# A change to a kernel

A Trainium2 kernel in Tile. Each change is traced through the code before it is run; then its result is given, and at the end why.

## The inputs

From the reference program:

~~~python
D_MODEL = 1024
BATCH = 1
SEQ = 512
DEPTH = 1
NORM_EPS = 1e-6
PLE_DIM = 256
RW_HEADS = 8
RW_HEAD_DIM = 64
RW_WIDTH = RW_HEADS * RW_HEAD_DIM
RW_DECAY_LORA = 64
RW_ICLR_LORA = 64
RW_GATE_LORA = 128
RW_GN_EPS = 64e-5
RW_COLS = 3 * RW_WIDTH + 2 * RW_DECAY_LORA + 2 * RW_ICLR_LORA + RW_GATE_LORA
MLA_HEADS = 8
MLA_NOPE_DIM = 64
MLA_ROPE_DIM = 32
MLA_V_DIM = 64
MLA_QK_DIM = MLA_NOPE_DIM + MLA_ROPE_DIM
MLA_Q_RANK = 256
MLA_KV_RANK = 128
MLA_COLS = MLA_Q_RANK + MLA_KV_RANK + MLA_ROPE_DIM
MLA_WIDTH = MLA_HEADS * MLA_V_DIM
ROPE_THETA = 10000.0
Q_BLOCK = 128
N_BRANCHES = 2
GATE_COLS = N_BRANCHES * D_MODEL
IN_COLS = RW_COLS + MLA_COLS + GATE_COLS
PEER_HEADS = 8
PEER_N_KEYS = 128
PEER_N_EXPERTS = PEER_N_KEYS * PEER_N_KEYS
PEER_TOPK = 16
PEER_QUERY_DIM = 256
PEER_HALF = PEER_QUERY_DIM // 2
TOKEN_BLOCK = 128
kernel_name = 'hybrid_rwkv7_mla_peer_block'
~~~

The reference program's inputs, by name, type and shape:

~~~text
x: float32 [1, 512, 1024]
p: float32 [1, 1, 512, 256]
positions: int32 [1, 512]
g_mix: float32 [1, 1024]
w_in: float32 [1, 1024, 4384]
rw_mu: float32 [1, 1920]
rw_w0: float32 [1, 2, 512]
rw_w2: float32 [1, 2, 64, 512]
rw_a0: float32 [1, 2, 512]
rw_a2: float32 [1, 2, 64, 512]
rw_g2: float32 [1, 128, 512]
rw_k_k: float32 [1, 512]
rw_k_a: float32 [1, 512]
rw_r_k: float32 [1, 512]
rw_gn_w: float32 [1, 512]
rw_gn_b: float32 [1, 512]
mla_g_qa: float32 [1, 256]
mla_w_qup: float32 [1, 256, 768]
mla_g_kva: float32 [1, 128]
mla_w_kvup: float32 [1, 128, 1024]
w_br_rwkv: float32 [1, 512, 1024]
w_br_mla: float32 [1, 512, 1024]
w_out: float32 [1, 1024, 1024]
g_ffn: float32 [1, 1024]
peer_w_q: float32 [1, 1024, 2048]
peer_sub_keys: float32 [1, 8, 2, 128, 128]
peer_u: float32 [1, 16384, 1024]
peer_v: float32 [1, 16384, 1024]
g_ple: float32 [1, 1024]
w_ple_gate: float32 [1, 1024, 1024]
w_ple_proj: float32 [1, 256, 1024]
g_final: float32 [1024]
~~~

## The kernel

This version passes the check below. Parts that the changes do not touch are left out, as marked.

~~~python
import itertools
import math
import numpy as np
import concourse.bass as bass
import concourse.tile as tile
from concourse import mybir
import concourse._compat as _compat
def _quiet(msg, *args, **kwargs):
    pass
_compat.warn_once_per_call_stack = _quiet
_compat.log.warn_once_per_call_stack = _quiet
F32 = mybir.dt.float32
F32R = mybir.dt.float32r
F16 = mybir.dt.float16
I32 = mybir.dt.int32
U32 = mybir.dt.uint32
AF = mybir.ActivationFunctionType
OP = mybir.AluOpType
AX = mybir.AxisListType
PSUM = bass.MemoryType.PSUM
DRAM = bass.MemoryType.DRAM
T, D = 512, 1024
NEXP = 16384
C0 = math.exp(-0.5)
_VEC = [("g_mix", 8), ("mu", 15), ("w0", 8), ("a0", 8), ("k_k", 4), ("k_a", 4), ("r_k", 4),
# ... lines 26 to 30 left out
NVEC = _o
def host_layout(x, p, positions, g_mix, w_in, rw_mu, rw_w0, rw_w2, rw_a0, rw_a2, rw_g2,
# ... lines 33 to 36 left out
    A = {}
# ... lines 38 to 47 left out
    vec = {"g_mix": cols(g_mix[0]), "mu": cols(rw_mu[0]), "w0": cols(rw_w0[0].reshape(-1)),
# ... lines 49 to 51 left out
           "inv": np.tile(inv, 8)[:, None]}
# ... lines 53 to 72 left out
    A["w_pg"] = c(w_ple_gate[0].reshape(8, 128, 1024))
    A["w_pp"] = c(w_ple_proj[0].reshape(2, 128, 1024))
    A["g_ple"] = c(g_ple)
    A["g_fin"] = c(g_final.reshape(1, 1024))
# ... lines 77 to 79 left out
def drive(main, fill):
    for need in main:
        while need > 0:
            got = next(fill, None)
            if got is None:
                break
            need -= got
def phase1(nc, tc, A, dbg):
    s = K()
    pool = tc.alloc_tile_pool
    s.const = const = pool(name="const", bufs=1)
    s.W = W = pool(name="w", bufs=2)
    s.WX, s.nw = None, 0
    vec = const.tile([128, NVEC], F32, name="vec")
    nc.sync.dma_start(vec, A["vecs"])
    s.V = V = lambda n, i: vec[:, VOFF[n] + i:VOFF[n] + i + 1]
    def wload(src, pl=None):
        raw = (pl or s.W).tile([128, 8, 128], F32, name="wraw", bufs=RAWB if pl else 3)
        nc.sync.dma_start(raw, src)
        s.nw += 1
        pl = pl or (s.WX if s.WX and s.nw % 3 == 0 else s.W)
        hi = pl.tile([128, 8, 128], F32R, name="whi")
        lo = pl.tile([128, 8, 128], F32R, name="wlo")
        nc.scalar.activation(hi, raw, AF.Copy)
        nc.vector.tensor_sub(lo, raw, hi.bitcast(F32))
        return hi, lo
    s.wload = wload
    def mm3(out, hi, lo, xh, xl, ks):
        n = len(ks)
        for i, (kw, kx) in enumerate(ks):
            nc.tensor.matmul(out, hi[:, kw], xh[:, kx], start=(i == 0), stop=False)
            nc.tensor.matmul(out, hi[:, kw], xl[:, kx], start=False, stop=False)
            nc.tensor.matmul(out, lo[:, kw], xh[:, kx], start=False, stop=(i == n - 1))
    s.mm3 = mm3
    def split(hi, lo, src):
        nc.scalar.activation(hi, src, AF.Copy)
        nc.vector.tensor_sub(lo, src, hi.bitcast(F32))
    s.split = split
    ones = const.tile([128, 128], F32, name="ones")
    nc.vector.memset(ones, 1.0)
    it = const.tile([128, 128], I32, name="it")
    nc.gpsimd.iota(it, pattern=[[1, 128]], base=0, channel_multiplier=-1)
    itf = const.tile([128, 128], F32, name="itf")
    nc.vector.tensor_copy(itf, it)
    s.ident = ident = const.tile([128, 128], F32, name="ident")
    nc.vector.tensor_scalar(ident, itf, 0.0, None, op0=OP.is_equal)
    mask = const.tile([128, 2, 64], F32, name="mask")
# ... lines 127 to 130 left out
    head2 = const.tile([128, 2], F32, name="head2")
    same = const.tile([128, 128], F32, name="same")
# ... lines 133 to 138 left out
    same64 = const.tile([128, 128], F32, name="same64")
# ... lines 140 to 142 left out
    def mm_tile(shape=(128, 512), tag="mm"):
        return (ppc if tag in "cu" else pp).tile(list(shape), F32, name=tag, tag=tag, bufs=1 if tag == "u" else None)
    s.mm_tile = mm_tile
    def col_sums(ps, sq, ind, first, last):
        for tb in range(4):
            nc.tensor.matmul(ps[:, tb], sq[:, tb * 128:tb * 128 + 128], ind, start=first and tb == 0,
                             stop=last and tb == 3)
    def rsqrt(dst, src, scale, eps, pl, tag):
        sh = list(src.shape)
        m = pl.tile(sh, F32, name=tag + "m", tag=tag + "m", bufs=2)
        r = pl.tile(sh, F32, name=tag + "r", tag=tag + "r", bufs=2)
        t = pl.tile(sh, F32, name=tag + "t", tag=tag + "t", bufs=2)
        nc.vector.tensor_scalar(m, src, scale, eps, op0=OP.mult, op1=OP.add)
        nc.scalar.activation(r, m, AF.Sqrt)
        nc.vector.reciprocal(r, r)
        nc.vector.tensor_mul(t, r, r)
        nc.vector.tensor_mul(t, t, m)
        nc.vector.tensor_scalar(t, t, -0.5, 1.5, op0=OP.mult, op1=OP.add)
        nc.vector.tensor_mul(dst, r, t)
    s.rsqrt = rsqrt
    def spread(ps, r, k, pl=None, tag="spr"):
        if k > 1:
            w = pl.tile([128, 4, k, 128 // k], F32, name="spr", tag=tag)
            nc.vector.tensor_copy(w, r[:, :, :, None].to_broadcast([128, 4, k, 128 // k]))
        for tb in range(4):
            lhs = r[:, tb].to_broadcast([128, 128]) if k == 1 else w[:, tb].rearrange("p k c -> p (k c)")
            nc.tensor.matmul(ps[:, tb * 128:tb * 128 + 128], lhs, ident, start=True, stop=True)
    s.BIG = XN = pool(name="xn", bufs=1, side="right")
    xh = XN.tile([128, 8, T], F32R, name="xh")
    xl = XN.tile([128, 8, T], F32R, name="xl")
    def norm_sum(ps, x, c, pl):
        sq = pl.tile([128, T], F32, name="sq")
        nc.scalar.activation(sq, x, AF.Square)
        col_sums(ps, sq, ones[:, 0:1], c == 0, c == 7)
    def norm_split(ps, src, gname, h, l, pl, keep=None):
        r = pl.tile([128, 4, 1], F32, name="rs")
        rsqrt(r, ps, 1.0 / D, 1e-6, pl, "ns")
        pr = s.mm_tile()
        spread(pr, r, 1)
        for c in range(8):
            xn = pl.tile([128, T], F32, name="xnt")
            nc.vector.scalar_tensor_tensor(xn, src[:, c], V(gname, c), pr, op0=OP.mult, op1=OP.mult)
            split(h[:, c], l[:, c], xn)
            if keep:
                keep(c, xn)
    s.norm_split = norm_split
    X0 = pool(name="x0", bufs=2)
    xT = X0.tile([128, 8, T], F32, name="xT", bufs=1)
    for c in range(8):
        nc.sync.dma_start(xT[:, c], A["xT"][:, c])
    ps = mm_tile((128, 4, 1))
# ... lines 194 to 197 left out
    def uchunk(oc, tag="mm"):
        hi, lo = wload(A["w_in"][oc])
        ps = mm_tile(tag=tag)
        mm3(ps, hi, lo, xh, xl, [(k, k) for k in range(8)])
        return ps
    UNS = 5200
    s.gdram = gdram = pool(name="gd", bufs=1, space=DRAM)
    gates_d = gdram.tile([16, 128, T], F32, name="gates_d")
    pk_d = gdram.tile([8, 128, 4096], F32, name="pk_d")
    v_d = gdram.tile([128, 8, 8, 64], F32, name="v_d")
    x_d = gdram.tile([128, 2, 32, 32], F32, name="x_d")
    xt_d = gdram.tile([128, 32, 32], F32, name="xt_d")
    MU = pool(name="mu", bufs=2)
    cqn = MU.tile([128, 3, T], F32, name="cqn", bufs=1)
    krs = MU.tile([64, T], F32, name="krs", bufs=1)
    R = pool(name="rw", bufs=1)
    WC = R.tile([128, 2, 4, 8], F32, name="wc")
    bonus = R.tile([128, 4, T], F32, name="bonus")
    lg = R.tile([128, T], F32, name="lg")
    Oa = R.tile([128, 4, T], F32, name="Oa")
    def prep():
        P = pool(name="prep", bufs=2)
        lw = P.tile([128, T], F32, name="lw", bufs=1)
        la = P.tile([128, T], F32, name="la", bufs=1)
        omu = P.tile([128, 15], F32, name="omu", bufs=1)
        hmu = P.tile([128, 15], F32, name="hmu", bufs=1)
# ... lines 224 to 226 left out
        oka = P.tile([128, 4], F32, name="oka", bufs=1)
        nc.vector.tensor_scalar(oka, vec[:, VOFF["k_a"]:VOFF["k_a"] + 4], -1.0, 1.0, op0=OP.mult, op1=OP.add)
        w2 = P.tile([128, 512], F32, name="w2", bufs=1)
        nc.gpsimd.dma_start(w2, A["w2"])
        a2 = P.tile([128, 512], F32, name="a2", bufs=1)
        nc.gpsimd.dma_start(a2, A["a2"])
        upad = [P.tile([128, T + 2], F32, name=f"upad{i}", bufs=1) for i in range(2)]
# ... lines 234 to 237 left out
        def shifted(oc, dst):
            ps = uchunk(oc)
            u = upad[cnt[0] % 2]
            cnt[0] += 1
            nc.scalar.activation(u[:, 1:T + 1], ps, AF.Copy, scale=hmu[:, oc:oc + 1])
            t = P.tile([128, T], F32, name="sht")
            nc.vector.tensor_add(t, u[:, 0:T], u[:, 2:T + 2])
            nc.vector.scalar_tensor_tensor(dst, ps, omu[:, oc:oc + 1], t, op0=OP.mult, op1=OP.add)
        reset = P.tile([128, 8, 64], F32, name="reset", bufs=1)
# ... lines 247 to 250 left out
        B = {}
        def new(name, key, shape=(128, T), bufs=2):
            B[key] = P.tile(list(shape), F32, name=name, bufs=bufs)
            return B[key]
        def u_k(c):
            kS = new("kS", ("k", c))
            kk = new("kk", ("kk", c))
            shifted(4 + c, kS)
            nc.scalar.mul(kk, kS, V("k_k", c))
            sq = P.tile([128, T], F32, name="sht")
            nc.scalar.activation(sq, kk, AF.Square)
            B["sq", c] = sq
        def k_norm(c):
# ... lines 264 to 266 left out
            n2 = P.tile([128, 4, 2], F32, name="n2")
            rn = P.tile([128, 4, 2], F32, name="rn")
            tn = P.tile([128, 4, 2], F32, name="tn")
# ... lines 270 to 281 left out
        def u_r(c):
            shifted(c, new("rS", ("r", c)))
        def u_v(c):
            shifted(8 + c, new("vS", ("v", c)))
        def w_a(c, d):
# ... lines 287 to 289 left out
            sg = P.tile([128, T], F32, name="sg", bufs=1)
# ... lines 291 to 295 left out
            L = P.tile([128, T], F32, name="L", bufs=1)
            nc.vector.tensor_tensor_scan(L, reset.rearrange("p c t -> p (c t)"), sg, 0.0, op0=OP.mult, op1=OP.add)
            E = new("E", ("E", c, d), (128, 8, 65))
# ... lines 299 to 303 left out
        def abkr(c, d):
            bi, ki = (0, 1) if d == 0 else (1, 0)
            BK = new("bk", ("bk", c, d), (128, 8, 2, 64))
            AR = new("ar", ("ar", c, d), (128, 8, 2, 64))
# ... lines 308 to 310 left out
            nb = P.tile([128, T], F32, name="nb", bufs=1)
# ... lines 312 to 314 left out
            kd = P.tile([128, T], F32, name="kd", bufs=1)
# ... lines 316 to 325 left out
        def gram(c, d):
            AR = B["ar", c, d]
            BKf = B["bk", c, d].rearrange("p c a t -> p c (a t)")
            for q in range(2):
                sl = slice(q * 64, q * 64 + 64)
                gm = P.tile([128, 8, 128], F32, name="gm")
# ... lines 332 to 342 left out
        def bkt_(c, d):
            BKf = B["bk", c, d].rearrange("p c a t -> p c (a t)")
            bkt = P.tile([128, 8, 128], F32, name="bkt", bufs=1)
            for half in range(2):
                pt = mm_tile((128, 4, 128), tag="c")
                for i in range(4):
                    nc.tensor.transpose(pt[:, i], BKf[:, half * 4 + i], ident)
                nc.scalar.activation(bkt[:, half * 4:half * 4 + 4], pt, AF.Copy)
            o = 2048 + (d * 4 + c) * 128
            nc.gpsimd.dma_start(pk_d[:, :, o:o + 128].rearrange("k s t -> s k t"), bkt)
        def v_t(c):
            vS = B["v", c]
            vRS = P.tile([128, 8, 2, 64], F32, name="vRS", bufs=1)
            nc.vector.tensor_copy(vRS[:, :, 0], vS[:, ::-1].rearrange("p (c t) -> p c t", t=64))
            nc.gpsimd.tensor_copy(vRS[:, :, 1], vS.rearrange("p (c t) -> p c t", t=64))
            vtok = P.tile([128, 8, 128], F32, name="vtok", bufs=1)
# ... lines 359 to 365 left out
            t = P.tile([128, T], F32, name="sht")
# ... lines 367 to 402 left out
    def inverse():
        UX = CH.tile([128, 2, 2, 32, 32], F32, name="UX", bufs=1)
        U, X = UX[:, 0], UX[:, 1]
        tmp = CH.tile([128, 2, 256], F32, name="xtmp", tag="sw", bufs=1)
# ... lines 407 to 421 left out
        XTt = CH.tile([128, 32, 32], F32, name="XTt", tag="yv")
# ... lines 423 to 425 left out
    def others():
# ... lines 427 to 432 left out
        for i in range(3):
            sq = MU.tile([128, T], F32, name="gt")
            nc.scalar.activation(sq, cqn[:, i], AF.Square, scale=1.0 / 16 if i < 2 else 1.0 / math.sqrt(128.0))
            col_sums(pss[:, i // 2], sq, ones[:, 0:1], i == 0, i == 2)
        rs = MU.tile([128, 2, 4, 1], F32, name="rs")
        rsqrt(rs, pss, 1.0, 1e-6, MU, "mr")
        ps = uchunk(18, "s")
# ... lines 440 to 447 left out
    def gates(i0, i1):
        for i in range(i0, i1):
            ps = uchunk(19 + i, "s")
            gt = MU.tile([128, T], F32, name="gt")
            nc.scalar.activation(gt, ps, AF.Sigmoid)
            nc.sync.dma_start(gates_d[i], gt)
            yield UNS
    YM = pool(name="ym", bufs=1, side="right")
    ymla = YM.tile([128, 4, T], F32, name="ymla")
    oth = itertools.chain(others(), gates(0, NG))
    drive(prep(), oth)
    for _ in oth:
        pass
    CH = pool(name="ch", bufs=2)
    M = pool(name="mla", bufs=2, side="right")
    def chain():
        xtv = xt_d.rearrange("(d h c) r k -> d h c r k", d=2, h=8)
        xv = x_d.rearrange("(d h c) b r k -> d c b r h k", d=2, h=8)
        XS = [CH.tile([128, 8, 64], F32, name=f"Xs{i}", bufs=1) for i in range(2)]
        for x in XS:
            nc.gpsimd.memset(x, 0.0)
        S = CH.tile([128, 8, 64], F32, name="S")
        nc.vector.memset(S, 0.0)
        wc = CH.tile([128, 4, 2, 8], F32, name="wcd", bufs=1)
# ... lines 472 to 475 left out
        L = {}
        def load(cc):
            pk = s.BIG.tile([128, 4096], F32, name="pk", tag="xh" if cc % 2 == 0 else "xl")
            nc.gpsimd.dma_start(pk, pk_d[cc])
            yv = CH.tile([128, 2, 8, 64], F32, name="yv")
            nc.gpsimd.dma_start(yv[64:128, 0], v_d[64:128, cc])
            nc.gpsimd.dma_start(yv[0:64, 1], v_d[0:64, cc])
            Xt = CH.tile([128, 8, 32], F32, name="Xt")
            for d in range(2):
                nc.gpsimd.dma_start(Xt[d * 64:d * 64 + 32], xtv[d, :, cc].rearrange("h r k -> r h k"))
                for b in range(2):
                    r0 = d * 64 + b * 32
                    nc.sync.dma_start(XS[cc % 2][r0:r0 + 32, :, b * 32:b * 32 + 32], xv[d, cc, b])
            L[cc] = (pk[:, 0:2048].rearrange("p (d h t) -> p d h t", d=2, h=8),
                     pk[:, 2048:3072].rearrange("p (d c t) -> p d c t", d=2, c=4),
                     pk[:, 3072:4096].rearrange("p (h a t) -> p h a t", h=8, a=2), yv, Xt)
        def pre1(cc):
# ... lines 493 to 498 left out
            ax = CH.tile([128, 8, 32], F32, name="ax")
# ... lines 500 to 505 left out
            zv = CH.tile([128, 8, 64], F32, name="zv")
            nc.scalar.activation(zv, pzv, AF.Copy)
            L[cc] += (ax, zv)
        def pre2(cc):
            ax = L[cc][5]
            px = mm_tile((128, 8, 32), tag="c")
            Xs = XS[cc % 2]
            for h in range(8):
                for o in (0, 64):
                    nc.tensor.matmul(px[o:o + 32, h], ax[o + 32:o + 64, h], Xs[o + 32:o + 64, h, 32:64],
                                     start=True, stop=True)
            for o in (0, 64):
                nc.vector.tensor_copy(Xs[o:o + 32, :, 32:64], px[o:o + 32])
# ... lines 519 to 525 left out
        for cc in range(8):
# ... lines 527 to 529 left out
            else:
# ... lines 531 to 534 left out
                z = CH.tile([128, 8, 64], F32, name="z")
# ... lines 536 to 543 left out
            if cc < 7:
                sw = CH.tile([128, 8, 64], F32, name="sw", bufs=1)
# ... lines 546 to 548 left out
            if cc < 7:
# ... lines 550 to 555 left out
                Sn = CH.tile([128, 8, 64], F32, name="S")
# ... lines 557 to 578 left out
            if cc < 7:
                S = Sn
        if dbg:
            nc.sync.dma_start(dbg["oa"], Oa)
        g2 = CH.tile([128, 512], F32, name="g2", tag="sw", bufs=1)
        nc.gpsimd.dma_start(g2, A["g2"])
        yield 2000
        for c in range(4):
# ... lines 587 to 589 left out
            sq = CH.tile([128, T], F32, name="gsq", tag="zv")
# ... lines 591 to 595 left out
            for c in (c - 1, c):
                ps = mm_tile((128, 4, 2), tag="c")
                col_sums(ps, L["sq", c], head2, True, True)
                rstd = CH.tile([128, 4, 2], F32, name="rstd")
# ... lines 600 to 612 left out
    def attn():
        wkv = M.tile([128, 2, 512], F32, name="wkv", bufs=1)
        nc.sync.dma_start(wkv, A["wkv"])
        posi = M.tile([128, T], I32, name="posi", tag="qh")
        nc.sync.dma_start(posi, A["pos"].to_broadcast([128, T]))
        ang = M.tile([128, T], F32, name="ang", tag="kh")
        nc.vector.tensor_copy(ang, posi)
        nc.vector.tensor_scalar(ang, ang, V("inv", 0), None, op0=OP.mult)
        nn = M.tile([128, T], F32, name="nn", tag="rt", bufs=1)
# ... lines 622 to 629 left out
        cosT = M.tile([128, T], F32, name="cosT", bufs=1)
        sinT = M.tile([128, T], F32, name="sinT", bufs=1)
# ... lines 632 to 635 left out
        sgn = M.tile([128, 1], F32, name="sgn", bufs=1)
        pid = M.tile([128, 1], I32, name="pid", bufs=1)
# ... lines 638 to 642 left out
        krt = M.tile([128, T], F32, name="krt", bufs=1)
        kr2 = M.tile([128, T], F32, name="kr2", tag="rt", bufs=1)
# ... lines 645 to 647 left out
        vt = M.tile([128, 4, 512], F32, name="vt", bufs=1)
# ... lines 649 to 653 left out
        YT = {}
        sc_ = 96.0 ** -0.5
        QK, EU = {}, {}
        def proj(h):
            wq = M.tile([128, 2, 128], F32, name="wq")
# ... lines 659 to 662 left out
            qh = M.tile([128, T], F32, name="qh")
            kh = M.tile([128, T], F32, name="kh")
            rt = M.tile([128, T], F32, name="rt", bufs=1)
# ... lines 666 to 674 left out
        def score(n):
            h, qb = divmod(n, 4)
            qh, kh = QK[h]
            ps = mm_tile(tag="s")
            nc.tensor.matmul(ps, qh[0:96, qb * 128:qb * 128 + 128], kh[0:96], start=True, stop=True)
            mx = M.tile([128, 4], F32, name="mx", bufs=6)
            nc.vector.tensor_reduce(mx[:, 0:1], ps, axis=AX.X, op=OP.max)
            nc.vector.tensor_scalar(mx[:, 1:2], mx[:, 0:1], -sc_, None, op0=OP.mult)
            e = M.tile([128, T], F32, name="e", bufs=EB)
            nc.scalar.activation(e, ps, AF.Exp, scale=sc_, bias=mx[:, 1:2], accum_out=mx[:, 2:3])
            nc.vector.reciprocal(mx[:, 3:4], mx[:, 2:3])
            EU[n] = e, mx
        def trans(n):
            e, mx = EU[n]
            pt = mm_tile((128, 4, 128), tag="mm")
            for kb in range(4):
                nc.tensor.transpose(pt[:, kb], e[:, kb * 128:kb * 128 + 128], ident)
            eT = M.tile([128, 4, 128], F32, name="eT", bufs=EB)
            if n % 2:
                nc.scalar.activation(eT, pt, AF.Copy)
            else:
                nc.vector.tensor_copy(eT, pt)
            EU[n] = eT, mx
        def pv(n):
# ... lines 699 to 703 left out
            if n % 8 == 0:
                YT[h // 2] = M.tile([128, 4, 128], F32, name="yt")
# ... lines 706 to 732 left out
    for _ in rest:
        pass
    M.release()
    def wbr(b):
        for j in range(4):
            hi, lo = wload(A["w_br"][b * 4 + j])
            for o in range(2):
                oc = j * 2 + o
                ps = mm_tile(tag="mm")
                mm3(ps, hi, lo, yh, yl, [(o * 4 + k, k) for k in range(4)])
                gt = HM.tile([128, T], F32, name="gt")
                nc.gpsimd.dma_start(gt, gates_d[b * 8 + oc])
                yield oc, ps, gt
    HM = pool(name="hm", bufs=2, side="right")
    mp = HM.tile([128, 8, T], F32, name="mp", bufs=1)
    yh = HM.tile([128, 4, T], F32R, name="yh", bufs=1)
    yl = HM.tile([128, 4, T], F32R, name="yl", bufs=1)
    for i in range(4):
        split(yh[:, i], yl[:, i], ymla[:, i])
    for oc, ps, gt in wbr(1):
# ... lines 753 to 755 left out
    s.x1T = x1T = s.BIG.tile([128, 8, T], F32, name="x1T", tag="xl")
    nc.sync.dma_start(x1T, A["xT"])
    H = pool(name="mrg", bufs=2)
    yh = H.tile([128, 4, T], F32R, name="yh", bufs=1)
    yl = H.tile([128, 4, T], F32R, name="yl", bufs=1)
    for i in range(4):
        split(yh[:, i], yl[:, i], Oa[:, i])
    mh = s.BIG.tile([128, 8, T], F32R, name="mh", tag="xh")
    ml = H.tile([128, 8, T], F32R, name="ml", bufs=1)
    for oc, ps, gt in wbr(0):
# ... lines 766 to 769 left out
    for oc in range(8):
        hi, lo = wload(A["w_out"][oc])
        ps = mm_tile()
        mm3(ps, hi, lo, mh, ml, [(k, k) for k in range(8)])
        nc.vector.tensor_add(x1T[:, oc], x1T[:, oc], ps)
        norm_sum(s.nsum, x1T[:, oc], oc, H)
    H.release()
    R.release()
    MU.release()
    HM.release()
    YM.release()
    if dbg:
        nc.sync.dma_start(dbg["x1T"], x1T)
    s.pp = pp
    s.hh = s.BIG.tile([128, 8, T], F32R, name="hh", tag="xh")
    return s
NG = 4
EB = 2
NEG = -3.0e38
GS = 32768.0
NDT = 384
CW, CN = 48, 70
RAWB = 3
PF = 3
ROWS = 3
G0 = 40
LEAD = 5
NA = 4
NS = 84
def phase2(nc, tc, s, A, out, dbg):
    pool = tc.alloc_tile_pool
    V, ident, split = s.V, s.ident, s.split
    BF = mybir.dt.bfloat16
    C2 = pool(name="c2", bufs=1, side="right")
    x1_d = s.gdram.tile([4, 128, D], F32, name="x1_d")
    h2t = C2.tile([128, D], F32, name="h2t")
    gate3 = C2.tile([128, 128], F32, name="gate3")
    e3 = C2.tile([128, 128], I32, name="e3")
    acc = C2.tile([128, D], F32, name="acc")
    pre = C2.tile([128, 128], F32, name="pre")
    def gather(table, hk):
        r = C2.tile([128, D], F32, name="row", bufs=ROWS)
        nc.gpsimd.indirect_dma_start(out=r, out_offset=None, in_=table,
                                     in_offset=bass.IndirectOffsetOnAxis(ap=e3[:, hk:hk + 1], axis=0))
        return r
    def g_unit(u):
        if u < 128:
            r = gather(A["u"], u)
            nc.vector.scalar_tensor_tensor(r, r, 1.0, h2t, op0=OP.mult, op1=OP.mult, accum_out=pre[:, u:u + 1])
            if u == 127:
                nc.scalar.activation(pre, pre, AF.Gelu)
                nc.vector.tensor_mul(pre, pre, gate3)
        elif u < 256:
            u -= 128
            r = gather(A["v"], u)
            if u == 0:
                nc.vector.tensor_scalar(acc, r, pre[:, 0:1], None, op0=OP.mult)
            else:
                nc.vector.scalar_tensor_tensor(acc, r, pre[:, u:u + 1], acc, op0=OP.mult, op1=OP.add)
    HN = pool(name="hn", bufs=1, side="right")
    hh = s.hh
    hl = HN.tile([128, 8, T], F32R, name="hl")
    PA = pool(name="pa", bufs=2, space=PSUM, side="right")
    PB = {"q": pool(name="pq", bufs=2, space=PSUM, side="right")}
    def pb(shape, tag):
        return PB[tag].tile(list(shape), F32, name=tag, tag=tag)
    s.mm_tile = lambda shape=(128, 512): pb(shape, "q")
    N2 = pool(name="n2", bufs=2)
    def keep(c, xn):
        if c % 4 == 0:
            s.pk = pb((128, 512), "q")
        nc.tensor.transpose(s.pk[:, c % 4 * 128:c % 4 * 128 + 128], xn[:, 384:512], ident)
        if c % 4 == 3:
            nc.scalar.activation(h2t[:, (c - 3) * 128:(c + 1) * 128], s.pk, AF.Copy)
    s.norm_split(s.nsum, s.x1T, "g_ffn", hh, hl, N2, keep)
    for tb in range(4):
        xt = N2.tile([128, D], F32, name="x1t")
        for half in range(2):
# ... lines 848 to 852 left out
    N2.release()
    s.pp.release()
    PB["g"] = pool(name="pg", bufs=4, space=PSUM)
    s.WX = pool(name="wx", bufs=1)
    GA = pool(name="ga", bufs=NA)
    RT = pool(name="rt", bufs=2)
    sv = RT.tile([128, 4, 16, 16], F32, name="sv", bufs=1)
    si = RT.tile([128, 4, 16, 16], U32, name="si", bufs=1)
    pT = [RT.tile([128, NDT], F16, name=f"pT{i}", bufs=1) for i in range(4)]
    io8 = RT.tile([128, 128, 8], F16, name="io8", bufs=1)
    nc.gpsimd.iota(io8, pattern=[[1, 128], [0, 8]], base=0, channel_multiplier=0, allow_small_or_imprecise_dtypes=True)
    io16 = RT.tile([128, 16, 16, 8], BF, name="io16", bufs=1)
    nc.gpsimd.iota(io16, pattern=[[1, 16], [0, 128]], base=0, channel_multiplier=0, allow_small_or_imprecise_dtypes=True)
    cands = [RT.tile([128, 8, CN], F32, name=f"cand{i}", bufs=1) for i in range(2)]
    for x in cands:
        nc.gpsimd.memset(x, NEG)
    def acts():
        for i in range(128):
            hi, lo = s.wload(A["uT"][i])
            pa = PA.tile([128, NDT], F32, name="pa")
# ... lines 873 to 877 left out
            ga = GA.tile([128, 12, 32], F32, name="gs", bufs=2) if spill else GA.tile([128, 12, 32], F32, name="ga")
# ... lines 879 to 883 left out
    GAT = []
    act = acts()
    s.gd = s.gdram.tile([12, 128, 128, 32], F32, name="gd")
    ga_d = s.gdram.tile([NS, 128, 12, 32], F32, name="ga_d")
    def routing():
        RW = pool(name="rw", bufs=2)
        sk = RW.tile([128, 16, 128], F32, name="sk", bufs=1)
        nc.sync.dma_start(sk, A["skT"])
        q_ = {}
        def scores(hc):
# ... lines 894 to 897 left out
            sc = RW.tile([128, 4, 128], F32, name="sc")
# ... lines 899 to 906 left out
        for hc in range(16):
# ... lines 908 to 910 left out
            qT = RW.tile([128, T], F32, name="qT")
# ... lines 912 to 918 left out
        OH = pool(name="oh", bufs=2)
        def pick(tb):
# ... lines 921 to 928 left out
            top = OH.tile([128, 8, 16], F32, name="top")
            pos = OH.tile([128, 8, 16], U32, name="pos")
# ... lines 931 to 937 left out
            ab = OH.tile([128, 2, 16, 8], BF, name="ab")
            t = OH.tile([128, 4, 128], F32, name="abt", bufs=1)
            u = OH.tile([128, 2, 2, 128], F32, name="abu", bufs=1)
            ti = OH.tile([128, 3, 128], U32, name="abi", bufs=1)
# ... lines 942 to 958 left out
            ij = OH.tile([128, 2, 16, 8], F32, name="ij")
            for c in range(2):
                lst = OH.tile([128, 16, 8], BF, name="lst")
                nc.vector.tensor_copy(lst, si[:, tb].rearrange("p (h c) k -> p c k h", c=2)[:, c])
                oh = OH.tile([128, 16, 16, 8], BF, name="ohr", bufs=1)
# ... lines 964 to 968 left out
            ge = OH.tile([128, 8, 16], F32, name="ge")
            zs = OH.tile([128, 8], F32, name="zs")
# ... lines 971 to 974 left out
            gt = (gate3 if tb == 3 else OH.tile([128, 128], F32, name="gtk")).rearrange("p (k h) -> p k h", h=8)
# ... lines 976 to 978 left out
        def group(b):
            st = OH.tile([128, 128, 32], F32, name="st")
            for t8 in range(4):
                t0 = b * 32 + t8 * 8
                sh = [128, 128, 8]
                oj, oi, oh, ol = (OH.tile(sh, F16, name=n) for n in ("oj", "oi", "ohi", "olo"))
# ... lines 985 to 999 left out
        ei, ej, _ = pick(3)
        nc.vector.scalar_tensor_tensor(e3, ei, 128.0, ej, op0=OP.mult, op1=OP.add)
        for tb in range(3):
# ... lines 1003 to 1017 left out
    def limited():
        for x in act:
            yield x
            if len(GAT) >= NA + NS:
                return
    lim = limited()
    drive(routing(), lim)
    for _ in lim:
# ... lines 1026 to 1029 left out
    PO = pool(name="po", bufs=1, space=PSUM)
    x1t = s.x1T.rearrange("p c t -> p (c t)").rearrange("p (b d) -> p b d", b=4)
    nc.sync.dma_start(x1t, x1_d.rearrange("b p d -> p b d"))
    po = [PO.tile([128, 2, 512], F32, name=f"po{i}") for i in range(3)]
    E = pool(name="ex", bufs=2)
    def rms(x, name, pl):
        sq = pl.tile([128, D], F32, name="sq", bufs=1)
        ss = pl.tile([128, 1], F32, name=name + "s")
        r = pl.tile([128, 1], F32, name=name + "q")
        nc.scalar.activation(sq, x, AF.Square, accum_out=ss)
        s.rsqrt(r, ss, 1.0 / D, 1e-6, pl, name)
        return r
    def final(tbs, F, z, tr):
        n = len(tbs) * 128
        gp = F.tile([128, D], F32, name="gp", bufs=1)
        nc.sync.dma_start(gp, A["g_ple"].to_broadcast([128, D]))
        gf = F.tile([128, D], F32, name="gf", bufs=1)
        nc.sync.dma_start(gf, A["g_fin"].to_broadcast([128, D]))
        praw = F.tile([128, 2, n], F32, name="praw", bufs=1)
        nc.sync.dma_start(praw, A["pT"][:, :, tbs[0] * 128:tbs[0] * 128 + n])
        ph = F.tile([128, 2, n], F32R, name="ph", bufs=1)
        pl = F.tile([128, 2, n], F32R, name="pl", bufs=1)
        split(ph, pl, praw)
        xh = F.tile([128, 8, n], F32R, name="xgh", bufs=1)
        xl = F.tile([128, 8, n], F32R, name="xgl", bufs=1)
        for j, tb in enumerate(tbs):
            x2 = x1t[:, tb]
            r = rms(x2, "fa", F)
            xg = F.tile([128, D], F32, name="xg")
            nc.vector.scalar_tensor_tensor(xg, x2, r, gp, op0=OP.mult, op1=OP.mult)
            for half in range(2):
                pt = tr()
                for i in range(4):
                    k = half * 4 + i
                    nc.tensor.transpose(pt[:, i * 128:i * 128 + 128], xg[:, k * 128:k * 128 + 128], ident)
                ks = slice(half * 4, half * 4 + 4)
                pt = pt.rearrange("p (k t) -> p k t", k=4)
                split(xh[:, ks, j * 128:j * 128 + 128], xl[:, ks, j * 128:j * 128 + 128], pt)
            yield 0
        zt = [[z(j, half) for half in range(2)] for j in range(len(tbs))]
        flat = lambda x: x.rearrange("p k c -> p (k c)")
        for k in range(8):
            wh, wl = s.wload(A["w_pg"][k].rearrange("p (k c) -> p k c", k=8))
            for j in range(len(tbs)):
                js = slice(j * 128, j * 128 + 128)
                for x, w in ((xh, wh), (xh, wl), (xl, wh)):
                    for half in range(2):
                        nc.tensor.matmul(zt[j][half], x[:, k, js], flat(w)[:, half * 512:half * 512 + 512],
                                         start=(k == 0 and x is xh and w is wh), stop=(k == 7 and x is xl))
            yield 0
        wp = [s.wload(A["w_pp"][k].rearrange("p (k c) -> p k c", k=8)) for k in range(2)]
        for j, tb in enumerate(tbs):
            js = slice(j * 128, j * 128 + 128)
            x3 = F.tile([128, D], F32, name="x3")
            for half in range(2):
                hs = slice(half * 512, half * 512 + 512)
                sg = F.tile([128, 512], F32, name="sg")
                nc.scalar.activation(sg, zt[j][half], AF.Sigmoid)
                pq = tr() if len(tbs) > 1 else zt[j][half]
                for k in range(2):
                    wh, wl = wp[k]
                    nc.tensor.matmul(pq, ph[:, k, js], flat(wh)[:, hs], start=(k == 0), stop=False)
                    nc.tensor.matmul(pq, ph[:, k, js], flat(wl)[:, hs], start=False, stop=False)
                    nc.tensor.matmul(pq, pl[:, k, js], flat(wh)[:, hs], start=False, stop=(k == 1))
                nc.vector.tensor_mul(sg, sg, pq)
                nc.vector.tensor_add(x3[:, hs], x1t[:, tb, hs], sg)
            r = rms(x3, "fb", F)
            nc.vector.scalar_tensor_tensor(x3, x3, r, gf, op0=OP.mult, op1=OP.mult)
            nc.gpsimd.dma_start(out[0, tb * 128:tb * 128 + 128], x3)
            yield 0
    NL = 120
    nu = 0
    last = None
    group4 = lambda a, b: [list(range(i, i + 4)) for i in range(a, b, 4)]
    order, fresh, wait = group4(0, NA), group4(NA + NS, 128), group4(NA, NA + NS)
    nf, nw = len(fresh), (NL - NA) // 4 - len(fresh)
    for k in range(nf + nw):
        order.append(fresh.pop(0) if (nf - len(fresh)) * (nf + nw) <= k * nf else wait.pop(0))
    order = sum(order + wait, [])
    G4 = {}
    def load(n):
        if n >= 128:
            return
        i = order[n]
        if i % 4 == 0:
            g4 = G4[i // 4] = E.tile([128, 12, 4, 32], F32, name="g4", bufs=3)
            nc.sync.dma_start(g4.rearrange("p b i t -> p b (i t)"),
                              s.gd[:, :, i:i + 4].rearrange("b j i t -> j b (i t)"))
        if NA <= i < NA + NS:
            GAT[i] = E.tile([128, 12, 32], F32, name="gl", bufs=PF + 1)
            nc.sync.dma_start(GAT[i], ga_d[i - NA])
    for n in range(PF):
        load(n)
    for n, i in enumerate(order):
        if n == NL:
# ... lines 1125 to 1127 left out
            F3 = pool(name="f3", bufs=1, side="right")
            nc.vector.tensor_add(x1t[:, 3], x1t[:, 3], acc)
            last = final([3], F3, lambda j, h: PA.tile([128, 512], F32, name="pa"),
                         lambda: PA.tile([128, 512], F32, name="pa"))
        if last:
            next(last, None)
# ... lines 1134 to 1139 left out
        wh = E.tile([128, NDT], F32R, name="wh")
        wl = E.tile([128, NDT], F32R, name="wl")
        split(wh, wl, ga.rearrange("p b t -> p (b t)"))
        vh, vl = s.wload(A["v"][i * 128:i * 128 + 128].rearrange("p (k c) -> p k c", k=8), E)
        vh = vh.rearrange("p k c -> p (k c)")
        vl = vl.rearrange("p k c -> p (k c)")
        for tb in range(3):
            ts = slice(tb * 128, tb * 128 + 128)
            for w, v in ((wh, vh), (wh, vl), (wl, vh)):
                for half in range(2):
                    hs = slice(half * 512, half * 512 + 512)
                    nc.tensor.matmul(po[tb][:, half], w[:, ts], v[:, hs],
                                     start=(n == 0 and w is wh and v is vh), stop=(n == 127 and w is wl))
# ... lines 1153 to 1155 left out
    for _ in last:
        pass
# ... lines 1158 to 1161 left out
    s.WX = None
    F = pool(name="fin", bufs=2)
    for tb in range(3):
        for half in range(2):
            xs = x1t[:, tb, half * 512:half * 512 + 512]
            nc.vector.tensor_add(xs, xs, po[tb][:, half])
    if dbg:
        nc.sync.dma_start(dbg["x2"].rearrange("(b p) d -> p b d", p=128), x1t)
    for _ in final([0, 1, 2], F, lambda j, h: po[j][:, h], lambda: PA.tile([128, 512], F32, name="pa")):
        pass
    F.release()
# ... lines 1173 to 1179 left out
def kernel(**inputs):
# ... lines 1181 to 1184 left out
    A = {n: nc.dram_tensor("in_" + n, a.shape, mybir.dt.from_np(a.dtype), kind="ExternalInput").ap()
         for n, a in arrays.items()}
    out = nc.dram_tensor("out_0", (1, T, D), F32, kind="ExternalOutput").ap()
# ... lines 1188 to 1193 left out
~~~

## The check

Each version is built for the chip and then run in the instruction-level simulator with its race detector on. The run must end, and the outputs must be finite and agree with the reference within bounds. A version can fail by a data race, a semaphore race, a deadlock, NaN or inf, wrong values, a read of memory that it has not written, or a refusal by the build. The simulator fills memory that was never written with NaN and refuses most reads of bytes that still belong to an earlier tile. Tile gives a tile its slot at its first write; tiles of one tag take their slots in the order in which the code first writes them, while other ready work may be reordered; a deadlock over slots is found when the kernel is built. The race detector takes semaphore waits and drains, with what follows from them, as order. Queue order serves between TensorE's matmuls and transposes, except in the row-tile case below; on another engine it does not order a compute instruction's write after an earlier compute instruction's read, whatever the distance. It also counts as data races, when nothing orders them, two engines on one PSUM bank and 32-partition quadrant, reads included; two matmuls from different row tiles of one tiling mode into one bank and quadrant; and two Pool instructions in which different Q7 cores both read or both write the same 16 partitions, the cores being counted from each operand's start partition. A wait on an engine's compute instruction covers its earlier compute instructions. Most reads of SBUF or PSUM bytes last written under another tensor's name are refused, padding included.

## Change 1, to the kernel above

~~~diff
--- before.py
+++ after.py
@@ -70,7 +70,7 @@
     A["uT"] = c(peer_u[0].reshape(128, 128, 8, 128).transpose(0, 3, 2, 1))
     A["u"] = c(peer_u[0])
     A["v"] = c(peer_v[0])
-    A["w_pg"] = c(w_ple_gate[0].reshape(8, 128, 1024))
+    A["w_pg"] = c(w_ple_gate[0].reshape(4, 2, 128, 2, 512).transpose(3, 0, 2, 1, 4).reshape(8, 128, 1024))
     A["w_pp"] = c(w_ple_proj[0].reshape(2, 128, 1024))
     A["g_ple"] = c(g_ple)
     A["g_fin"] = c(g_final.reshape(1, 1024))
@@ -89,17 +89,17 @@
     pool = tc.alloc_tile_pool
     s.const = const = pool(name="const", bufs=1)
     s.W = W = pool(name="w", bufs=2)
-    s.WX, s.nw = None, 0
+    s.WX, s.E, s.nw = None, 0, 0
     vec = const.tile([128, NVEC], F32, name="vec")
     nc.sync.dma_start(vec, A["vecs"])
     s.V = V = lambda n, i: vec[:, VOFF[n] + i:VOFF[n] + i + 1]
-    def wload(src, pl=None):
-        raw = (pl or s.W).tile([128, 8, 128], F32, name="wraw", bufs=RAWB if pl else 3)
+    def wload(src, pl=None, row=False):
+        raw = (pl if pl is s.E else s.W).tile([128, 8, 128], F32, name="wraw", bufs=RAWB if pl is s.E else 3)
         nc.sync.dma_start(raw, src)
         s.nw += 1
         pl = pl or (s.WX if s.WX and s.nw % 3 == 0 else s.W)
-        hi = pl.tile([128, 8, 128], F32R, name="whi")
-        lo = pl.tile([128, 8, 128], F32R, name="wlo")
+        hi = pl.tile([128, 8, 128], F32R, name="whi", **(dict(tag="row", bufs=ROWS) if row else {}))
+        lo = pl.tile([128, 8, 128], F32R, name="wlo", **(dict(tag="row", bufs=ROWS) if row else {}))
         nc.scalar.activation(hi, raw, AF.Copy)
         nc.vector.tensor_sub(lo, raw, hi.bitcast(F32))
         return hi, lo
@@ -755,6 +755,13 @@
     ppc.release()
     s.x1T = x1T = s.BIG.tile([128, 8, T], F32, name="x1T", tag="xl")
     nc.sync.dma_start(x1T, A["xT"])
+    PL = pool(name="ple", bufs=2)
+    praw = W.tile([128, 8, 128], F32, name="wraw", bufs=3)
+    nc.sync.dma_start(praw, A["pT"].rearrange("p a (b t) -> p (a b) t", t=128))
+    plh = PL.tile([128, 8, 128], F32R, name="ph", bufs=1)
+    pll = PL.tile([128, 8, 128], F32R, name="pl", bufs=1)
+    split(plh, pll, praw)
+    pw = [wload(A["w_pp"][k].rearrange("p (k c) -> p k c", k=8), PL) for k in range(2)]
     H = pool(name="mrg", bufs=2)
     yh = H.tile([128, 4, T], F32R, name="yh", bufs=1)
     yl = H.tile([128, 4, T], F32R, name="yl", bufs=1)
@@ -774,10 +781,23 @@
         nc.vector.tensor_add(x1T[:, oc], x1T[:, oc], ps)
         norm_sum(s.nsum, x1T[:, oc], oc, H)
     H.release()
-    R.release()
-    MU.release()
     HM.release()
     YM.release()
+    s.pp_d = gdram.tile([4, 128, D], F32, name="pp_d")
+    flat = lambda x: x.rearrange("p k c -> p (k c)")
+    for tb in range(4):
+        for half in range(2):
+            ps = mm_tile()
+            hs = slice(half * 512, half * 512 + 512)
+            for k in range(2):
+                (wh, wl), kt = pw[k], k * 4 + tb
+                nc.tensor.matmul(ps, plh[:, kt], flat(wh)[:, hs], start=(k == 0), stop=False)
+                nc.tensor.matmul(ps, plh[:, kt], flat(wl)[:, hs], start=False, stop=False)
+                nc.tensor.matmul(ps, pll[:, kt], flat(wh)[:, hs], start=False, stop=(k == 1))
+            st = PL.tile([128, T], F32, name="pst")
+            nc.scalar.activation(st, ps, AF.Copy)
+            nc.gpsimd.dma_start(s.pp_d[tb, :, hs], st)
+    s.left = [PL, R, MU]
     if dbg:
         nc.sync.dma_start(dbg["x1T"], x1T)
     s.pp = pp
@@ -850,7 +870,8 @@
                 nc.tensor.transpose(pt[:, i * 128:i * 128 + 128], s.x1T[:, half * 4 + i, tb * 128:tb * 128 + 128], ident)
             nc.scalar.activation(xt[:, half * 512:half * 512 + 512], pt, AF.Copy)
         nc.gpsimd.dma_start(x1_d[tb], xt)
-    N2.release()
+    for x in [N2] + s.left:
+        x.release()
     s.pp.release()
     PB["g"] = pool(name="pg", bufs=4, space=PSUM)
     s.WX = pool(name="wx", bufs=1)
@@ -1031,75 +1052,74 @@
     x1t = s.x1T.rearrange("p c t -> p (c t)").rearrange("p (b d) -> p b d", b=4)
     nc.sync.dma_start(x1t, x1_d.rearrange("b p d -> p b d"))
     po = [PO.tile([128, 2, 512], F32, name=f"po{i}") for i in range(3)]
-    E = pool(name="ex", bufs=2)
-    def rms(x, name, pl):
-        sq = pl.tile([128, D], F32, name="sq", bufs=1)
-        ss = pl.tile([128, 1], F32, name=name + "s")
-        r = pl.tile([128, 1], F32, name=name + "q")
-        nc.scalar.activation(sq, x, AF.Square, accum_out=ss)
-        s.rsqrt(r, ss, 1.0 / D, 1e-6, pl, name)
-        return r
-    def final(tbs, F, z, tr):
-        n = len(tbs) * 128
-        gp = F.tile([128, D], F32, name="gp", bufs=1)
-        nc.sync.dma_start(gp, A["g_ple"].to_broadcast([128, D]))
-        gf = F.tile([128, D], F32, name="gf", bufs=1)
-        nc.sync.dma_start(gf, A["g_fin"].to_broadcast([128, D]))
-        praw = F.tile([128, 2, n], F32, name="praw", bufs=1)
-        nc.sync.dma_start(praw, A["pT"][:, :, tbs[0] * 128:tbs[0] * 128 + n])
-        ph = F.tile([128, 2, n], F32R, name="ph", bufs=1)
-        pl = F.tile([128, 2, n], F32R, name="pl", bufs=1)
-        split(ph, pl, praw)
-        xh = F.tile([128, 8, n], F32R, name="xgh", bufs=1)
-        xl = F.tile([128, 8, n], F32R, name="xgl", bufs=1)
-        for j, tb in enumerate(tbs):
-            x2 = x1t[:, tb]
-            r = rms(x2, "fa", F)
-            xg = F.tile([128, D], F32, name="xg")
-            nc.vector.scalar_tensor_tensor(xg, x2, r, gp, op0=OP.mult, op1=OP.mult)
-            for half in range(2):
-                pt = tr()
-                for i in range(4):
-                    k = half * 4 + i
-                    nc.tensor.transpose(pt[:, i * 128:i * 128 + 128], xg[:, k * 128:k * 128 + 128], ident)
-                ks = slice(half * 4, half * 4 + 4)
-                pt = pt.rearrange("p (k t) -> p k t", k=4)
-                split(xh[:, ks, j * 128:j * 128 + 128], xl[:, ks, j * 128:j * 128 + 128], pt)
+    s.E = E = pool(name="ex", bufs=2)
+    flat = lambda x: x.rearrange("p k c -> p (k c)")
+    tr = lambda: PA.tile([128, 512], F32, name="pa")
+    def ple_in(tb, xh, xl):
+        x2 = x1t[:, tb]
+        ss = F3.tile([128, 1], F32, name="ss")
+        r = F3.tile([128, 1], F32, name="r")
+        nc.scalar.activation(sq, x2, AF.Square, accum_out=ss)
+        s.rsqrt(r, ss, 1.0 / D, 1e-6, F3, "fa")
+        xg = F3.tile([128, D], F32, name="xg")
+        nc.vector.scalar_tensor_tensor(xg, x2, r, gp, op0=OP.mult, op1=OP.mult)
+        for half in range(2):
+            pt = tr()
+            for i in range(4):
+                k = half * 4 + i
+                nc.tensor.transpose(pt[:, i * 128:i * 128 + 128], xg[:, k * 128:k * 128 + 128], ident)
+            ks = slice(half * 4, half * 4 + 4)
+            split(xh[:, ks], xl[:, ks], pt.rearrange("p (k t) -> p k t", k=4))
+    def ple_mm(xs, z):
+        for half in range(2):
+            zt = [z(j, half) for j in range(len(xs))]
+            for kp in range(4):
+                wh, wl = s.wload(A["w_pg"][half * 4 + kp].rearrange("p (k c) -> p k c", k=8))
+                for (xh, xl), zj in zip(xs, zt):
+                    for k in range(2):
+                        ws = slice(k * 512, k * 512 + 512)
+                        for x, w in ((xh, wh), (xh, wl), (xl, wh)):
+                            nc.tensor.matmul(zj, x[:, kp * 2 + k], flat(w)[:, ws],
+                                             start=(kp + k == 0 and x is xh and w is wh), stop=(kp + k == 4 and x is xl))
+                yield half, zt
+    def ple_out(tb, half, z, st):
+        if half == 0:
+            st["p"] = F3.tile([128, D], F32, name="ppt")
+            nc.gpsimd.dma_start(st["p"], s.pp_d[tb])
+            st["ss"] = F3.tile([128, 2], F32, name="fs", bufs=4)
+        hs = slice(half * 512, half * 512 + 512)
+        x3, ss = x1t[:, tb, hs], st["ss"]
+        sg = F3.tile([128, 512], F32, name="sg")
+        nc.scalar.activation(sg, z, AF.Sigmoid)
+        nc.vector.tensor_mul(sg, sg, st["p"][:, hs])
+        nc.vector.tensor_add(x3, x3, sg)
+        nc.scalar.activation(sg, x3, AF.Square, accum_out=ss[:, half:half + 1])
+        m, r, t = (F3.tile([128, 1], F32, name="f" + n, bufs=6) for n in "mrt")
+        if half == 0:
+            nc.vector.tensor_scalar(m, ss[:, 0:1], 1.0 / D, 1e-6, op0=OP.mult, op1=OP.add)
+            st["m"] = m
+            return
+        nc.vector.scalar_tensor_tensor(m, ss[:, 1:2], 1.0 / D, st["m"], op0=OP.mult, op1=OP.add)
+        nc.scalar.activation(r, m, AF.Sqrt)
+        nc.vector.reciprocal(r, r)
+        nc.vector.tensor_mul(t, r, r)
+        nc.vector.tensor_mul(t, t, m)
+        nc.vector.tensor_scalar(t, t, -0.5, 1.5, op0=OP.mult, op1=OP.add)
+        nc.vector.tensor_mul(r, r, t)
+        for h in range(2):
+            hs = slice(h * 512, h * 512 + 512)
+            nc.vector.scalar_tensor_tensor(x1t[:, tb, hs], x1t[:, tb, hs], r, gf[:, hs], op0=OP.mult, op1=OP.mult)
+            (nc.gpsimd, nc.sync)[h].dma_start(out[0, tb * 128:tb * 128 + 128, hs], x1t[:, tb, hs])
+    def ple(tbs, xs, z):
+        sts = [{} for _ in tbs]
+        for n, (half, zt) in enumerate(ple_mm(xs, z)):
+            if n % 4 == 3:
+                for tb, zj, st in zip(tbs, zt, sts):
+                    ple_out(tb, half, zj, st)
             yield 0
-        zt = [[z(j, half) for half in range(2)] for j in range(len(tbs))]
-        flat = lambda x: x.rearrange("p k c -> p (k c)")
-        for k in range(8):
-            wh, wl = s.wload(A["w_pg"][k].rearrange("p (k c) -> p k c", k=8))
-            for j in range(len(tbs)):
-                js = slice(j * 128, j * 128 + 128)
-                for x, w in ((xh, wh), (xh, wl), (xl, wh)):
-                    for half in range(2):
-                        nc.tensor.matmul(zt[j][half], x[:, k, js], flat(w)[:, half * 512:half * 512 + 512],
-                                         start=(k == 0 and x is xh and w is wh), stop=(k == 7 and x is xl))
-            yield 0
-        wp = [s.wload(A["w_pp"][k].rearrange("p (k c) -> p k c", k=8)) for k in range(2)]
-        for j, tb in enumerate(tbs):
-            js = slice(j * 128, j * 128 + 128)
-            x3 = F.tile([128, D], F32, name="x3")
-            for half in range(2):
-                hs = slice(half * 512, half * 512 + 512)
-                sg = F.tile([128, 512], F32, name="sg")
-                nc.scalar.activation(sg, zt[j][half], AF.Sigmoid)
-                pq = tr() if len(tbs) > 1 else zt[j][half]
-                for k in range(2):
-                    wh, wl = wp[k]
-                    nc.tensor.matmul(pq, ph[:, k, js], flat(wh)[:, hs], start=(k == 0), stop=False)
-                    nc.tensor.matmul(pq, ph[:, k, js], flat(wl)[:, hs], start=False, stop=False)
-                    nc.tensor.matmul(pq, pl[:, k, js], flat(wh)[:, hs], start=False, stop=(k == 1))
-                nc.vector.tensor_mul(sg, sg, pq)
-                nc.vector.tensor_add(x3[:, hs], x1t[:, tb, hs], sg)
-            r = rms(x3, "fb", F)
-            nc.vector.scalar_tensor_tensor(x3, x3, r, gf, op0=OP.mult, op1=OP.mult)
-            nc.gpsimd.dma_start(out[0, tb * 128:tb * 128 + 128], x3)
-            yield 0
-    NL = 120
+    NL, LT = 116, 4
     nu = 0
-    last = None
+    last, G = None, []
     group4 = lambda a, b: [list(range(i, i + 4)) for i in range(a, b, 4)]
     order, fresh, wait = group4(0, NA), group4(NA + NS, 128), group4(NA, NA + NS)
     nf, nw = len(fresh), (NL - NA) // 4 - len(fresh)
@@ -1125,51 +1145,65 @@
             while len(GAT) < 128:
                 next(act)
             HN.release()
-            F3 = pool(name="f3", bufs=1, side="right")
+            F3 = pool(name="f3", bufs=2, side="right")
+            gp = F3.tile([128, D], F32, name="gp", bufs=1)
+            nc.sync.dma_start(gp, A["g_ple"].to_broadcast([128, D]))
+            gf = F3.tile([128, D], F32, name="gf", bufs=1)
+            nc.sync.dma_start(gf, A["g_fin"].to_broadcast([128, D]))
+            sq = C2.tile([128, D], F32, name="sq", tag="row", bufs=ROWS)
+            XG = s.BIG.tile([128, 4, 8, 128], F32R, name="xg4", tag="xh")
+            XF = F3.tile([128, 2, 8, 128], F32R, name="xg2", bufs=1)
+            xs = [(XG[:, 2], XG[:, 3]), (XF[:, 0], XF[:, 1]), (XG[:, 0], XG[:, 1])]
             nc.vector.tensor_add(x1t[:, 3], x1t[:, 3], acc)
-            last = final([3], F3, lambda j, h: PA.tile([128, 512], F32, name="pa"),
-                         lambda: PA.tile([128, 512], F32, name="pa"))
-        if last:
-            next(last, None)
+            ple_in(3, *xs[2])
+            last = ple([3], xs[2:], lambda j, h: tr())
+        if last and n > NL:
+            for _ in range(2):
+                next(last, None)
         load(n + PF)
         ready = max([NA + NS] + [j + 1 for j in order[:n + LEAD] if j >= NA + NS])
         while len(GAT) < ready:
             next(act)
         ga = GAT[i]
         nc.vector.tensor_mul(ga, ga, G4[i // 4][:, :, i % 4])
-        wh = E.tile([128, NDT], F32R, name="wh")
-        wl = E.tile([128, NDT], F32R, name="wl")
+        wh = E.tile([128, NDT], F32R, name="wh", bufs=LT)
+        wl = E.tile([128, NDT], F32R, name="wl", bufs=LT)
         split(wh, wl, ga.rearrange("p b t -> p (b t)"))
-        vh, vl = s.wload(A["v"][i * 128:i * 128 + 128].rearrange("p (k c) -> p k c", k=8), E)
-        vh = vh.rearrange("p k c -> p (k c)")
-        vl = vl.rearrange("p k c -> p (k c)")
+        pl = E
+        if n == 126:
+            pl = s.WX
+        elif n == 127:
+            pl = C2
+        vh, vl = s.wload(A["v"][i * 128:i * 128 + 128].rearrange("p (k c) -> p k c", k=8), pl, pl is C2)
+        G.append((n, wh, wl, flat(vh), flat(vl)))
+        if 128 - LT <= n < 127:
+            continue
         for tb in range(3):
             ts = slice(tb * 128, tb * 128 + 128)
-            for w, v in ((wh, vh), (wh, vl), (wl, vh)):
+            for m, wh, wl, vh, vl in G:
+                for w, v in ((wh, vh), (wh, vl), (wl, vh)):
+                    for half in range(2):
+                        hs = slice(half * 512, half * 512 + 512)
+                        nc.tensor.matmul(po[tb][:, half], w[:, ts], v[:, hs],
+                                         start=(m == 0 and w is wh and v is vh), stop=(m == 127 and w is wl))
+            if n == 127:
                 for half in range(2):
-                    hs = slice(half * 512, half * 512 + 512)
-                    nc.tensor.matmul(po[tb][:, half], w[:, ts], v[:, hs],
-                                     start=(n == 0 and w is wh and v is vh), stop=(n == 127 and w is wl))
+                    x2 = x1t[:, tb, half * 512:half * 512 + 512]
+                    nc.vector.tensor_add(x2, x2, po[tb][:, half])
+                ple_in(tb, *xs[tb])
+        G.clear()
         while nu < min(256, G0 + n * (256 - G0) // (NL - 2)):
             g_unit(nu)
             nu += 1
-    for _ in last:
-        pass
+    if dbg:
+        nc.sync.dma_start(dbg["x2"].rearrange("(b p) d -> p b d", p=128), x1t)
+    for tbs in ([0, 1], [2]):
+        for _ in ple(tbs, [xs[tb] for tb in tbs], lambda j, h: po[tbs[j]][:, h]):
+            pass
     F3.release()
     E.release()
     GA.release()
     s.WX.release()
-    s.WX = None
-    F = pool(name="fin", bufs=2)
-    for tb in range(3):
-        for half in range(2):
-            xs = x1t[:, tb, half * 512:half * 512 + 512]
-            nc.vector.tensor_add(xs, xs, po[tb][:, half])
-    if dbg:
-        nc.sync.dma_start(dbg["x2"].rearrange("(b p) d -> p b d", p=128), x1t)
-    for _ in final([0, 1, 2], F, lambda j, h: po[j][:, h], lambda: PA.tile([128, 512], F32, name="pa")):
-        pass
-    F.release()
     PO.release()
     PA.release()
     C2.release()
~~~

### Trace

1. Diff inventory.
   - `host_layout`: `w_pg` is re-laid as [half*4+kp][p][k*512+c].
   - `wload`: the raw tile goes to E only if `pl is s.E`, else to W; `row` puts hi and lo in tag "row".
   - Phase 1: new pool PL (ph, pl, whi, wlo, pst), `praw` in W's tag "wraw", 8 PSUM products stored to `pp_d`; PL, R and MU are released later, via `s.left`.
   - Phase 2 start: releases N2, then `s.left`.
   - Tail: `final` becomes `ple_in`, `ple_mm`, `ple_out`, `ple`; NL goes from 120 to 116; LT=4.
   - Loop: F3 gets bufs=2; `sq` takes tag "row"; XG takes BIG's tag "xh"; wh and wl get 4 slots; matmuls of n=124..127 are batched through G; the last output goes through `po` again.

2. Does the new weight layout match its use? `reshape(4, 2, 128, 2, 512)` has axes (kp, k, p, half, c); `transpose(3, 0, 2, 1, 4)` gives (half, kp, p, k, c). Block half*4+kp therefore has row p and columns k*512+c. `ple_mm` multiplies `x[:, kp*2+k]` by `flat(w)[:, k*512:k*512+512]`, so the contraction rows are (kp*2+k)*128+p. Start needs kp+k==0, so only (0,0) with xh and wh. Stop needs kp+k==4, which only (3,1) gives. One start and one stop per bank.

3. Is the moved PLE projection right? The removed code sliced `A["pT"]` as [128, 2, n], so "p a (b t) -> p (a b) t" gives index a*4+b; `kt = k * 4 + tb` matches. `plh[:, kt]` is [128,128], the rhs 512 wide, one bank. start is at k=0's first product, stop at k=1's third. PL holds two whi and two wlo, exactly the two `pw` entries. `pp_d` is a DRAM tile, written by `nc.gpsimd.dma_start(s.pp_d[tb, :, hs], st)` and read as `s.pp_d[tb]`, [128,1024]; Tile orders the two through the tile. Every one of its 8 half-blocks is written.

4. `s.E` starts as 0, so could `pl is s.E` be true for `pl=None`? `None is 0` is false, so phase 1 keeps W with 3 raw slots. In the expert loop `pl` is E and raw is E's with RAWB=3. For WX or C2, raw comes from W. `ROWS` is a module global defined before any call.

5. Pool order. Left stack at phase 1's end: const, W, MU, R, PL, H; H is released first. Right: HM then YM, as before. Phase 2 puts N2 on top, then releases N2, PL, R, MU. It is last-in, first-out. At the end F3 (right, over C2) goes, then E, GA, WX (left); the `fin` pool is gone together with its release.

6. Space while H is live, in bytes: const about 3,904; W 28,672; MU 12,544 visible; R 18,688; PL 4,096*6+4,096 = 28,672; H 36,864 visible; BIG 32,768; YM 8,192; HM 36,864. Sum 207,168 against about 208 KiB. The margin is about 5,700, but parts of `others`, the `wbr(0)` body and the constants are left out, so the total cannot be closed. A further two-slot [128, T] tile (4,096) would still fit.

7. Space after n=116: const 3,904; W 28,672; WX 8,192; GA 9,216; E 18,432+6,144+12,288+12,288+16,384 = 65,536; BIG 32,768; C2 22,016; F3 gp and gf 8,192, xg2 8,192, xg 8,192, ppt 8,192, sg 4,096, about 32 small slots 1,024 = 37,888. Sum 208,192, which is about 4,600 under the limit of about 212,800. RT must already be gone, as GA lies beneath it and is released with no RT release printed later. It fits on what is printed.

8. Does batching four trips deadlock over slots? For n=124..126 the `continue` runs before the matmuls. wh and wl: 4 live, 4 slots. E's whi and wlo: n=124 and 125, 2 slots; n=126 uses WX's single slot; n=127 uses two "row" slots. Row has 3: `sq` is written first, at n=116, then hi and lo. No gather remains: nu reaches 40+114*216//114 = 256 at the end of n=114. That closes rows.

9. Is WX free at n=126, and untouched until n=127's matmuls? From the expert loop on, its other users are `acts` and `ple_mm`. `acts` is drained by n=116, which `while len(GAT) < 128` ensures. `last` advances twice per trip from n=117: yields 1-2, 3-4, 5-6, 7-8 at n=117..120; the eighth includes `ple_out` for half 1. It is exhausted at n=121, so the removed `for _ in last` loses nothing. The next WX loads follow the n=127 matmuls.

10. Are accumulation flags right across G? Tuples carry their own m; start needs m==0 with wh and vh, stop m==127 with wl. Names rebound by the inner loop are not used afterwards in that trip. For n<124 G holds one entry and is cleared. Each `po[tb][:, half]` is a bank, with one open group.

11. Order with NL=116: nf=10, nw=28-10=18. Fresh groups pop at k=0, 3, 6, 9, 12, 14, 17, 20, 23, 26, never adjacent; the last covers n=108..111. So GA's four slots meet no denser demand, and all fresh are consumed before 116.

12. XG takes BIG's "xh" slot from `hh`. Are readers finished? `acts` is drained before XG's first write in `ple_in(3, *xs[2])`; Tile makes the new tile wait for release. xs[2] is used for block 3, then rewritten by `ple_in(2, ...)` at n=127, after block 3's matmuls were traced by n=120; Tile orders the overwrite. Both are fully written (ks 0:4 and 4:8) before any matmul.

13. Reusing `po` as gate output: `tensor_add(x2, x2, po[tb][:, half])` reads it before the start=True matmul, a tracked write after read. ScalarE's sigmoid on half 0 and TensorE on half 1 are in different banks. For block 3 z is a "pa" tile: 2 slots, `acts` done, the transposes evacuated first.

14. Output arithmetic: `m` = ss0/D + 1e-6 + ss1/D; r = one Newton step on 1/sqrt(m), same as `rsqrt`. In-place x1t is safe: `ple_in` has read it before, and the residual is needed there only. ppt has 2 slots for tbs 0 and 1; fm has 6, with at most 4 in use. In half 0, r and t are never written, so they take no slot and are never read. The dbg x2 dump now holds a normalized block 3, which matters only with dbg.

15. Weighing: no fault found. The riskiest new access is the WX and "row" reuse at n=126 and 127, closed by `last` finishing at n=120 and gathers at n=114. Left is the tight space sum of step 6. The forecast is a pass.

Verdict before the run: it passes the check (chance of passing: 80 in 100).

### Result

The version passed the check.

## Why change 1 passed

A near version deadlocked:

~~~text
DeadlockException: Deadlock detected!
Tile fm_18367 (needed by I-18370, InstTensorScalarPtr from kernel.py::1103) is waiting for a slot of tag 'fm' (without tag= or offset=, a tile's tag is its name) of pool 'f3' (bufs=2); all of that tag's slots are held by fm_18274, fm_18286.
Tile fs_18450 (needed by I-18455, InstActivation from kernel.py::1097) is waiting for a slot of tag 'fs' (without tag= or offset=, a tile's tag is its name) of pool 'f3' (bufs=2); all of that tag's slots are held by fs_18268, fs_18280.
If the tiles on a line above must be live at the same time, raise bufs= for their tag or give some of them another tag.
[cut]
~~~

From that version to this one:

~~~diff
--- before.py
+++ after.py
@@ -1058,5 +1058,4 @@
     def ple_in(tb, xh, xl):
         x2 = x1t[:, tb]
-        sq = C2.tile([128, D], F32, name="sq", tag="row", bufs=ROWS)
         ss = F3.tile([128, 1], F32, name="ss")
         r = F3.tile([128, 1], F32, name="r")
@@ -1088,5 +1087,5 @@
             st["p"] = F3.tile([128, D], F32, name="ppt")
             nc.gpsimd.dma_start(st["p"], s.pp_d[tb])
-            st["ss"] = F3.tile([128, 2], F32, name="fs")
+            st["ss"] = F3.tile([128, 2], F32, name="fs", bufs=4)
         hs = slice(half * 512, half * 512 + 512)
         x3, ss = x1t[:, tb, hs], st["ss"]
@@ -1096,5 +1095,5 @@
         nc.vector.tensor_add(x3, x3, sg)
         nc.scalar.activation(sg, x3, AF.Square, accum_out=ss[:, half:half + 1])
-        m, r, t = (F3.tile([128, 1], F32, name="f" + n) for n in "mrt")
+        m, r, t = (F3.tile([128, 1], F32, name="f" + n, bufs=6) for n in "mrt")
         if half == 0:
             nc.vector.tensor_scalar(m, ss[:, 0:1], 1.0 / D, 1e-6, op0=OP.mult, op1=OP.add)
@@ -1152,4 +1151,5 @@
             gf = F3.tile([128, D], F32, name="gf", bufs=1)
             nc.sync.dma_start(gf, A["g_fin"].to_broadcast([128, D]))
+            sq = C2.tile([128, D], F32, name="sq", tag="row", bufs=ROWS)
             XG = s.BIG.tile([128, 4, 8, 128], F32R, name="xg4", tag="xh")
             XF = F3.tile([128, 2, 8, 128], F32R, name="xg2", bufs=1)
~~~

The easiest place to break is `ple([0, 1], ...)`. At half 0, `ple_out` writes an `m` for block 0 and another for block 1 and keeps each in `st["m"]`. At half 1, block 0 must write a third `m` while reading the first: `scalar_tensor_tensor(m, ss[:, 1:2], 1.0 / D, st["m"], ...)`. Three slots of tag 'fm' are therefore live at once.

The near version took F3's default of 2. Its message fits: fm_18274 and fm_18286 hold both slots (likely the half-0 sums), and I-18370, a TensorScalarPtr, cannot write fm_18367. The first sum is freed only by that very instruction. `bufs=6` in the `m, r, t` line removes the cycle; 3 would cover this count (not run).

The 'fs' line of the message is likely a consequence. fs_18450, awaited by an Activation, fits block 2's `accum_out`, while fs_18268 and fs_18280 are blocks 0 and 1's sums, last read by the blocked half-1 step. With 'fm' deep enough, two 'fs' slots would probably do (not run); `bufs=4` is slack.

The deciding rule, from the message and the check: a tag's tiles wait for a slot at first write, so `bufs` must cover those live together.

On a chip. No chip run of this version is shown, and a pass in the simulator leaves that open.

The trace in hindsight. The forecast was right. Step 14 decided it: "fm has 6, with at most 4 in use" is the count the near version lacked; recounted, two half-0 and two half-1 sums make 4, and by the count 3 is the least that works (not run). One phrase of step 11 does not hold: "no denser demand". With NL = 120 the same loop popped a fresh group at every third k (0, 3, ..., 27), and now k = 12 and 14 are only two apart; the groups are still never adjacent, as the step says. The sums in steps 6 and 7 recount to 207,168 and 208,192 bytes, but both rest on left-out lines, the constants among them; the result settles that the build found room. Step 7's claim that RT is gone also rests on left-out lines. Step 15 ranked the WX and "row" reuse as riskiest, whereas the near run broke on 'fm'; the 'fs' tag was not counted.

To carry over. When a change splits a per-block computation into passes that run over several blocks and keeps a small tile from the first pass for the second, count the kept tiles plus the new one against that tag's `bufs`.
